# A change to a kernel

A Trainium2 kernel in Tile. Each change is traced through the code before it is run; then its result is given, and at the end why.

## The inputs

From the reference program:

~~~python
D_MODEL = 1024
BATCH = 1
SEQ = 256
DEPTH = 1
HEAD_DIM = 64
N_BRANCH = 4
BRANCH_WIDTH = D_MODEL // 2
SWA_HEADS = BRANCH_WIDTH // HEAD_DIM
SWA_KV_HEADS = SWA_HEADS // 4
SWA_WINDOW = 128
SWA_BLOCK = 128
CONV_CH = BRANCH_WIDTH
CONV_WIDTH = 31
FOX_HEADS = BRANCH_WIDTH // HEAD_DIM
FOX_QBLOCK = 128
FOX_FGATE_BIAS = 3.0
MOBA_HEADS = BRANCH_WIDTH // HEAD_DIM
MOBA_BLOCK = 256
MOBA_TOPK = 3
MOBA_QCHUNK = 128
D_FF = 2816
FFN_CONV_WIDTH = 3
REL_BUCKETS = 32
REL_MAX_DIST = 128
N_BIAS_HEADS = SWA_HEADS + MOBA_HEADS
EPS = 1e-6
NEG = -1e30
IN_SIZES = (
    SWA_HEADS * HEAD_DIM, SWA_KV_HEADS * HEAD_DIM, SWA_KV_HEADS * HEAD_DIM,
    2 * CONV_CH,
    FOX_HEADS * HEAD_DIM, FOX_HEADS * HEAD_DIM, FOX_HEADS * HEAD_DIM, FOX_HEADS,
    MOBA_HEADS * HEAD_DIM, MOBA_HEADS * HEAD_DIM, MOBA_HEADS * HEAD_DIM,
    N_BRANCH * D_MODEL,
)
D_IN = sum(IN_SIZES)
IN_SPLITS = tuple(int(s) for s in np.cumsum(IN_SIZES)[:-1])
CHUNK = 64
Q_BLOCK = 128
X_HEADS = 4
def setup_inputs(seed=0):
    out = dict(first_inputs(seed))
    for name, value in second_inputs(seed + 1).items():
        if name != "x":
            out[name + "_2"] = value
    return out
def setup_inputs(seed=0):
    import zlib
    import numpy as np
    out = dict(_drawn_inputs(seed))
    spreads = {}
    factors = {'sinks': 3.907,
     'lambda_k2_2': 3.256,
     'xattn_norm_g_2': 5.12,
     'mem_norm_g_2': 5.295,
     'b_gu_2': 47.185,
     'b_down_2': 54.216,
     'final_norm_g_2': 7.928,
     'ffn_norm_g_2': 6.332,
     'b_router_2': 8.0}
    for name, (base, spread) in spreads.items():
        noise = np.random.default_rng([zlib.crc32(name.encode()), seed]).standard_normal(out[name].shape)
        drawn = base * np.exp(spread * noise) if base else spread * noise
        out[name] = __import__('jax').numpy.asarray(drawn.astype(out[name].dtype))
    for name, factor in factors.items():
        out[name] = (out[name] * factor).astype(out[name].dtype)
    return out
~~~

## The kernel

This version passes the check below. Parts that the changes do not touch are left out, as marked.

~~~python
import math
from contextlib import ExitStack, contextmanager
import numpy as np
import concourse.bass as bass
import concourse.tile as tile
from concourse import mybir
from concourse._compat import with_exitstack
from concourse.masks import make_identity
F32 = mybir.dt.float32
F32R = mybir.dt.float32r
BF16 = mybir.dt.bfloat16
I32 = mybir.dt.int32
U32 = mybir.dt.uint32
AF = mybir.ActivationFunctionType
ALU = mybir.AluOpType
AX = mybir.AxisListType
PSUM = bass.MemoryType.PSUM
NEG = -1e30
P = 128
T = 256
D = 1024
DFF = 2816
NFC = DFF // P
NE = 32
# ... lines 25 to 31 stand in the diff
    large = 16 + (np.log(np.maximum(d, 1) / 16) / math.log(8) * 16).astype(np.int64)
    b = np.where(d < 16, d, np.minimum(large, 31))
    return [int(np.argmax(b == i)) for i in range(32)] + [T]
@with_exitstack
def kernel_body(ctx: ExitStack, tc: tile.TileContext, A, out, probe=None, stop=None):
    nc = tc.nc
    V, S, G, PE = nc.vector, nc.scalar, nc.gpsimd, nc.tensor
    ld = nc.sync.dma_start
    ldc = nc.sync.dma_start
    def stopped(n):
        return stop is not None and stop == n
    def pr(name, ap):
        if probe and name in probe:
            ld(probe[name], ap)
    last = {}
    def mark():
        return dict(last)
    @contextmanager
    def behind(m):
        with ExitStack() as es:
            for ins in m.values():
                es.enter_context(tc.issue_after(ins.ins))
            yield
    const = ctx.enter_context(tc.tile_pool(name="const", reuse_waits="tile", bufs=1))
    rawp = ctx.enter_context(tc.tile_pool(name="raw", reuse_waits="tile", bufs=NRAW))
    rawx = ctx.enter_context(tc.tile_pool(name="raw_x", reuse_waits="tile", bufs=SLOTS.count("x")))
    bs_ = ctx.enter_context(ExitStack())
    splitp = bs_.enter_context(tc.tile_pool(name="split", reuse_waits="tile", bufs=3))
    be = ctx.enter_context(ExitStack())
    pn = be.enter_context(tc.tile_pool(name="pn", reuse_waits="tile", bufs=1))
    b0 = ctx.enter_context(ExitStack())
    small = b0.enter_context(tc.tile_pool(name="small0", reuse_waits="tile", bufs=2))
    pst = {}
    def psum_phase(name, **tags):
        if "es" in pst:
            pst["es"].close()
        pst["es"] = ctx.enter_context(ExitStack())
        pst["pool"] = pst["es"].enter_context(tc.tile_pool(name=f"ps_{name}", reuse_waits="tile", bufs=1, space=PSUM))
        pst["tags"] = tags
    def ps(name, tag="mm"):
        return pst["pool"].tile([P, 512], F32, tag=tag, name=name, bufs=pst["tags"][tag])
    psum_phase("b1", mm=3, sc=2, tr=2, y=1)
# ... lines 74 to 76 left out
    G.memset(nhalf, -0.5)
    cmask = small.tile([P, T], F32, name="cmask", bufs=1)
    G.memset(cmask, 0.0)
    G.affine_select(out=cmask[:, P:], in_=cmask[:, P:], pattern=[[-1, P]], compare_op=ALU.is_ge,
# ... lines 81 to 83 left out
    G.memset(tri, 1.0)
    G.affine_select(out=tri[:, :P], in_=tri[:, :P], pattern=[[1, P]], compare_op=ALU.is_ge,
                    fill=0.0, base=0, channel_multiplier=-1)
    def warm(n, tag):
        pw = ps(f"warm{rawc[0]}", tag)
        rawc[0] += 1
        for _ in range(n):
            PE.matmul(pw[:, :P], nhalf[:, 0:1].to_broadcast([P, P]), nhalf[:, 0:1].to_broadcast([P, P]),
# ... lines 92 to 94 left out
    x_t = const.tile([P, 2, D], F32, name="x_t")
    for b in range(2):
        ld(x_t[:, b, :], A["x"][0, b * P:(b + 1) * P, :])
# ... lines 98 to 131 left out
    def raw_tile(shape, pieces):
        rawc[0] += 1
        t = rawp.tile(shape, F32, tag="raw", name=f"raw{rawc[0]}")
        for dst, src in pieces(t):
            last["R"] = ld(dst, src)
# ... lines 137 to 139 left out
    def split(src, shape, eng=None):
        rawc[0] += 1
        hi = splitp.tile(shape, F32R, tag="wh", name=f"wh{rawc[0]}")
        lo = splitp.tile(shape, F32R, tag="wl", name=f"wl{rawc[0]}")
        S.copy(hi, src)
        last["lo"] = (eng or V).tensor_sub(lo, src, hi.bitcast(F32))
        return hi, lo
    def mm3_f(o, w, act, nk, first=True, last=True):
        (wh, wl), (ah, al) = w, act
        for k in range(nk):
            PE.matmul(o, wh[:, k, :], ah[:, k, :], start=first and k == 0, stop=False)
            PE.matmul(o, wh[:, k, :], al[:, k, :], start=False, stop=False)
            PE.matmul(o, wl[:, k, :], ah[:, k, :], start=False, stop=last and k == nk - 1)
    def mm3_t(o, act, k, w, j, first, last):
# ... lines 154 to 156 left out
        PE.matmul(o, al[:, k, :], wh[:, j, :], start=False, stop=last)
    def hilo(hi, lo, src, scale=None):
        if scale is None:
            S.copy(hi, src)
            r = V.tensor_sub(lo, src, hi.bitcast(F32))
        else:
            S.activation(hi, src, AF.Copy if isinstance(scale, float) else AF.Identity, scale=scale)
            r = V.scalar_tensor_tensor(lo, src, scale, hi.bitcast(F32), op0=ALU.mult, op1=ALU.subtract)
# ... lines 165 to 194 left out
    def rstd_of(ss, n, eps, w=1):
        r = small.tile([P, w], F32, tag="rstd", name=f"rstd{rawc[0]}", bufs=4)
        rawc[0] += 1
        V.tensor_scalar(r, ss, 1.0 / n, eps, op0=ALU.mult, op1=ALU.add)
        G.tensor_tensor(r, r, nhalf[:, :w], op=ALU.pow)
        return r
    def sums(name):
        return small.tile([P, 2, 2], F32, tag="ss", name=f"{name}_ss", bufs=2)
    def sq(ss, junk, src, h, b, eng=None):
        if eng is V:
            V.scalar_tensor_tensor(junk, src, 1.0 / D, src, op0=ALU.mult, op1=ALU.mult, accum_out=ss[:, h, b:b + 1])
        else:
            S.activation(junk, src, AF.Square, scale=1.0 / 32, accum_out=ss[:, h, b:b + 1])
    def half(h):
        return slice(h * 512, (h + 1) * 512)
    def rstd2(ss, eps, r):
        V.scalar_tensor_tensor(r, ss[:, 0, :], eps, ss[:, 1, :], op0=ALU.add, op1=ALU.add)
        G.tensor_tensor(r, r, nhalf[:, :2], op=ALU.pow)
        return r
    def small_r(name):
        return small.tile([P, 2], F32, tag="rs2", name=f"{name}_r", bufs=2)
    def scaled(xs, src, r):
        for h in range(2):
            for b in range(2):
                V.tensor_scalar(xs[:, b, half(h)], src[:, b, half(h)], r[:, b:b + 1], None, op0=ALU.mult)
# ... lines 220 to 228 left out
    def to_f(dst, src, g, name, part=(0, 1, 2, 3), pstag="tr"):
        for c2 in part:
            pt = turn(src, c2, name, pstag)
            for i in range(2):
                c = 2 * c2 + i
                r = hilo(dst[0][:, c, :], dst[1][:, c, :], pt[:, i * T:(i + 1) * T], scale=g[:, c:c + 1])
        return r
    b1 = b0
    p1 = b1.enter_context(tc.tile_pool(name="b1", reuse_waits="tile", bufs=1))
    w_in = A["w_in"][0]
    xs = pn.tile([P, 2, D], F32, tag="xs", name="h1_xs", bufs=1)
    ss = sums("h1")
    for b in range(2):
        for h in range(2):
            sq(ss, xs[:, b, half(h)], x_t[:, b, half(h)], h, b, V if h else S)
    scaled(xs, x_t, rstd2(ss, 1e-6, small_r("h1")))
    hact = f_pair(pn, "h1")
    h1_last = {"V": to_f(hact, xs, vec["ln1"], "h1")}
# ... lines 247 to 249 left out
    def rel_bias():
        frev = p1.tile([16, NJ], F32, tag="xln", name="frev")
        starts = bucket_starts()
        for b in range(32):
            j0, j1 = T - starts[b + 1], T - starts[b]
            G.tensor_copy(frev[:, j0:j1], rbt[:, b:b + 1].to_broadcast([16, j1 - j0]))
        G.memset(frev[:, T:], NEG)
        G.memset(frev[0:8, 0:P], NEG)
        return frev
    def scr_steps():
        with behind({"R": last["R"]}):
            ld(scr1, frev)
        yield
        with behind({"R": last["R"]}):
            ld(scr, scr1.unsqueeze(1).to_broadcast([16, P, NJ]))
        yield
    def toeplitz(name, h0):
        t = pn.tile([P, 8, T], F32, tag="t8", name=name, bufs=2)
        with behind({"R": last["R"]}):
# ... lines 269 to 273 left out
    G.memset(hconv[:, :, 0:30], 0.0)
    def taps(c, on_v):
        def first():
            (V if on_v else G).tensor_scalar(convo[:, c, :], hconv[:, c, 0:T], vec["conv_w"][:, c:c + 1],
                                             vec["conv_b"][:, c:c + 1], op0=ALU.mult, op1=ALU.add)
        yield first
        for k in range(1, 31):
            def tap(k=k):
                w = vec["conv_w"][:, k * 4 + c:k * 4 + c + 1]
                if on_v:
                    V.scalar_tensor_tensor(convo[:, c, :], hconv[:, c, k:k + T], w, convo[:, c, :],
                                           op0=ALU.mult, op1=ALU.add)
                else:
                    if not prod:
                        prod.append(p1.tile([P, T + 272], F32, tag="xln", name="prod"))
                    G.tensor_scalar(prod[0][:, :T], hconv[:, c, k:k + T], w, 0.0, op0=ALU.mult, op1=ALU.add)
                    G.tensor_add(convo[:, c, :], convo[:, c, :], prod[0][:, :T])
# ... lines 291 to 301 left out
    def ub_chunks():
        nonlocal frev, scr_step
        for c in range(0, 4, 1):
# ... lines 305 to 307 left out
            ua = split(t[:, :, 0, :], [P, 8, P], None if c else G)
            pa = ps(f"ub_a{c}")
            mm3_f(pa[:, :T], ua, hact, 8)
            ug = split(t[:, :, 1, :], [P, 8, P], None if c else G)
            if c == 0:
                with behind({"lo": last["lo"]}):
# ... lines 314 to 318 left out
            S.activation(th, pg[:, :T], AF.Tanh, scale=0.5)
            V.scalar_tensor_tensor(hconv[:, c, 30:], th, 1.0, pa[:, :T], op0=ALU.add, op1=ALU.mult)
# ... lines 321 to 334 left out
    for g0, g1 in ((0, 388), (388, 774), (774, 1160)):
        n = g1 - g0
        po = [ps(f"tg{g0}_{b}") for b in range(2)]
        for k0 in range(0, 8, 4):
            def pieces(t):
                r = []
                for d0, w, s0 in tcols:
                    a, b = max(d0, g0), min(d0 + w, g1)
                    if a < b:
                        src = w_in[k0 * P:(k0 + 4) * P, s0 + a - d0:s0 + b - d0]
                        r.append((t[:, :, a - g0:b - g0], src.rearrange("(k p) c -> p k c", p=P)))
# ... lines 346 to 359 left out
        for b in range(2):
            for a, z in ((g0, min(NA, g1)), (max(g0, NA), g1)):
                if a < z:
                    S.copy(vcols(b, a, z - a), po[b][:, a - g0:z - g0])
    def qk_group(name, col0, n, scale_n):
        t = pn.tile([P, n, T], F32, tag="k8", name=name, bufs=2)
        for c, u in enumerate(f_units(w_in, col0, n)):
            po = ps(f"{name}{c}")
            mm3_f(po[:, :T], u, hact, 8)
            S.activation(t[:, c, :], po[:, :T], AF.Copy, scale=0.125 if c < scale_n else 1.0)
            fill(4)
        return t
    def swa_qk():
        t = pn.tile([P, 5, T], F32, tag="k8", name="swaqk", bufs=2)
        tr = [raw_tile([P, 8, 2, P], lambda t_: [
            (t_[:, :, 0, :], kview(w_in, slice(h * P, (h + 1) * P))),
            (t_[:, :, 1, :], kview(w_in, slice((h + 2) * P, (h + 3) * P)))]) for h in range(2)]
        for c in range(4):
# ... lines 378 to 382 left out
            S.activation(t[:, c, :], po[:, :T], AF.Copy, scale=0.125)
            fill(4)
        for u in f_units(w_in, 512, 1):
            po = ps("swak")
            mm3_f(po[:, :T], u, hact, 8)
            S.copy(t[:, 4, :], po[:, :T])
            fill(4)
        return t
    def attention(name, qk, kchunk, vcol, bias, sink=None, extra=None, cq=None):
        yh = p1.tile([P, 4, T], F32R, tag="yh", name=f"{name}_yh", bufs=3)
        yl = p1.tile([P, 4, T], F32R, tag="yl", name=f"{name}_yl", bufs=3)
        for p in range(4):
# ... lines 395 to 397 left out
            for b in (1, 0):
                n = (b + 1) * P
                sc = [ps(f"{name}s{p}{b}{j}", "sc") for j in range(2)]
                for j in range(2):
                    PE.matmul(sc[j][:, :n], qk[j * 64:(j + 1) * 64, p, b * P:(b + 1) * P],
                              qk[j * 64:(j + 1) * 64, kchunk(p), 0:n], start=True, stop=extra is None)
                for j in range(2):
                    if extra is not None:
# ... lines 406 to 408 left out
                    V.tensor_tensor_reduce(out=nl[:, :n], in0=sc[j][:, :n], in1=bias(p, j)[:, T - n:],
                                           scale=-1.0, scalar=sink[0](p, j) if sink else 3.0e38,
                                           op0=ALU.add, op1=ALU.min, accum_out=nm[:, i:i + 1])
                    eb = nm[:, i:i + 1]
                    if cq is not None:
# ... lines 414 to 418 left out
                    S.activation(pm[:, :n], nl[:, :n], AF.Exp, bias=eb, scale=-1.0,
                                 accum_out=den[:, i:i + 1])
                    pt_[j, b] = pm
            if sink is not None:
# ... lines 423 to 429 left out
            for j in range(2):
# ... lines 431 to 439 left out
                S.copy(pts, ptr[:, :384])
# ... lines 441 to 460 left out
    v5 = load_vecs("v5", [("attn", r128(A["attn_norm_g_2"]), 8), ("xattn", r128(A["xattn_norm_g_2"]), 8),
# ... lines 462 to 464 left out
                     ("last", A["final_norm_g_2"].rearrange("(c p) -> c p", p=P), 8)])
# ... lines 466 to 473 left out
    V.tensor_scalar(ab, ab, 1.0, None, op0=ALU.add)
    S.activation(lg, ab, AF.Ln)
    V.tensor_scalar(y0, y0, 0.0, None, op0=ALU.min)
# ... lines 477 to 486 left out
    G.memset(nlr, 0.0)
    G.memset(pick, 0.0)
    for q in range(3):
        rows_ = slice(32 * q, 32 * q + 8)
        G.tensor_copy(pick[rows_, :], ident[rows_, rows_])
        for b in range(2):
            G.tensor_copy(nlr[:, b, rows_], nlf[:, b * 8:(b + 1) * 8])
# ... lines 494 to 504 left out
    def fox_extra(sc, p, j, b):
        h = 2 * p + j
        n = (b + 1) * P
        PE.matmul(sc[:, :n], pick[:72, h:h + 1].to_broadcast([72, P]), crow[:72, :n], start=False, stop=True)
# ... lines 509 to 515 left out
    merged = pn.tile([P, 8, T], F32, tag="xs", name="merged", bufs=1)
    def gate_proj(n, y, first):
        gu = f_units(w_in, 4872 + n * D, 8)
        wb = A["w_br"][0, n]
        for d2 in range(4):
            cols = slice(d2 * T, (d2 + 1) * T)
            for i in range(2):
# ... lines 523 to 527 left out
                S.activation(tg, pg[:, :T], AF.Tanh, scale=0.5, bias=vec["b_gate"][:, n * 8 + d:n * 8 + d + 1])
# ... lines 529 to 540 left out
                if first:
                    V.scalar_tensor_tensor(merged[:, d, :], tg, 1.0, pp[:, :T], op0=ALU.add, op1=ALU.mult)
                else:
                    V.scalar_tensor_tensor(tg, tg, 1.0, pp[:, :T], op0=ALU.add, op1=ALU.mult)
                    G.tensor_add(merged[:, d, :], merged[:, d, :], tg)
# ... lines 546 to 559 left out
    for b in range(2):
# ... lines 561 to 565 left out
        V.bn_stats(out=bs, in_=pt)
        V.bn_aggr(out=mv, in_=bs)
        r = rstd_of(mv[:, 1:2], 1.0, 1e-6)
        V.tensor_scalar(xln[:, b, :], pt, mv[:, 0:1], r, op0=ALU.subtract, op1=ALU.mult)
    yb = (p1.tile([P, 4, T], F32R, tag="yh", name="yb_h", bufs=3),
          p1.tile([P, 4, T], F32R, tag="yl", name="yb_l", bufs=3))
    for c in range(4):
# ... lines 573 to 576 left out
        S.activation(hb, pt[:, :T], AF.Identity, scale=vec["cln_g"][:, c:c + 1], bias=vec["cln_b"][:, c:c + 1])
        th = small.tile([P, T], F32, tag="th", name=f"clth{c}")
        S.activation(th, hb, AF.Tanh)
        V.scalar_tensor_tensor(hb, th, 1.0, hb, op0=ALU.add, op1=ALU.mult)
# ... lines 581 to 583 left out
    mem_t = p1.tile([P, 2, D], F32, tag="memt", name="mem_t")
    for b in range(2):
        ld(mem_t[:, b, :], A["mem_2"][0, b * P:(b + 1) * P, :])
    mj = p1.tile([P, D], F32, tag="convo", name="mj")
    ss = sums("hm")
    for b in range(2):
        for h in range(2):
            sq(ss, mj[:, half(h)], mem_t[:, b, half(h)], h, b, V if h else S)
# ... lines 592 to 595 left out
    mv_ = pn.tile([P, 2, D], F32, tag="k8", name="mv_", bufs=2)
    wkv = A["w_ckv_2"][0]
    def mem_k_units():
        for c, u in enumerate(f_units(wkv, 0, 8)):
            po = ps(f"mk{c}")
            mm3_f(po[:, :T], u, hm, 8)
            S.copy(mk[:, c, :], po[:, :T])
            yield
    def mem_v(h):
        return dense_steps(hm, wkv, D + h * 512, 512, 8,
                           lambda b, po: S.copy(mv_[:, b, h * 512:(h + 1) * 512], po))
# ... lines 607 to 609 left out
    def go(g, n=99):
        for _ in range(n):
            if next(g, g) is g:
# ... lines 613 to 618 left out
    for c in range(8):
        hilo(mg[0][:, c, :], mg[1][:, c, :], merged[:, c, :], scale=0.5)
    def add_x(h, ss, junk=None):
        def f(b, po):
            V.tensor_add(x_t[:, b, half(h)], po, x_t[:, b, half(h)])
            sq(ss, ps(f"jk{rawc[0]}", "y") if junk is None else junk[:, b, half(h)], x_t[:, b, half(h)], h, b)
        return f
    xs = pn.tile([P, 2, D], F32, tag="xs", name="h2_xs", bufs=1)
    ss = sums("h2")
    for h in range(2):
        dense_t(mg, A["w_out"][0], h * 512, 512, 8, add_x(h, ss, xs))
    scaled(xs, x_t, rstd2(ss, 1e-6, small_r("h2")))
    pr("xm", x_t)
# ... lines 632 to 638 left out
    small = b2.enter_context(tc.tile_pool(name="small2", reuse_waits="tile", bufs=2))
    h2 = f_pair(pn, "h2")
    to_f(h2, xs, vec["ln2"], "h2", pstag="da")
    go(mem_v(0))
    gb = p2.tile([P, D], F32, name="fg")
    ldc(gb, A["final_g"].unsqueeze(0).broadcast_to([P, D]))
    gb_2 = p2.tile([P, D], F32, name="fg2")
# ... lines 646 to 652 left out
    def rotary_and_lambda():
# ... lines 654 to 665 left out
        for nm, quarter in (("sin", 0.0), ("cos", 0.25)):
            kk = p2.tile([P, 2, 8], F32, name=f"rk_{nm}")
            rr = const.tile([P, 2, 8], F32, name=f"rr_{nm}")
            V.tensor_scalar(kk, ang, 1.0 / (2 * math.pi), quarter, op0=ALU.mult, op1=ALU.add)
            V.tensor_scalar(kk, kk, MAGIC, None, op0=ALU.add)
            V.tensor_scalar(kk, kk, MAGIC, None, op0=ALU.subtract)
            V.scalar_tensor_tensor(rr, kk, -C1, ang, op0=ALU.mult, op1=ALU.add)
            V.scalar_tensor_tensor(rr, kk, -C2, rr, op0=ALU.mult, op1=ALU.add)
            V.scalar_tensor_tensor(rr, kk, -C3, rr, op0=ALU.mult, op1=ALU.add)
            V.tensor_scalar(rr, rr, quarter * 2 * math.pi, 3.1415925, op0=ALU.add, op1=ALU.min)
            V.tensor_scalar(rr, rr, -3.1415925, None, op0=ALU.max)
            S.activation(rr, rr, AF.Sin)
            sc_.append(rr)
# ... lines 679 to 684 left out
        V.tensor_scalar(ls[:, 2:3], ls[:, 2:3], LAM_INIT, None, op0=ALU.subtract)
# ... lines 686 to 688 left out
    iota_s = const.tile([P, CAP], F32, name="iota_s")
# ... lines 690 to 692 left out
    def expert_constants():
        ld(wr, A["w_router_2"][0].rearrange("(k p) e -> p k e", p=P))
        ld(brt, A["b_router_2"].broadcast_to([P, NE]))
        G.iota(iota_e, pattern=[[1, NE]], base=0, channel_multiplier=0, allow_small_or_imprecise_dtypes=True)
        G.iota(iota_s, pattern=[[1, CAP]], base=1, channel_multiplier=0, allow_small_or_imprecise_dtypes=True)
# ... lines 698 to 702 left out
        bg_raw = p2.tile([NE, 2 * D], F32, name="bg_raw")
# ... lines 704 to 711 left out
    def ff_conv(u, cc, name):
# ... lines 713 to 715 left out
        last["S"] = S.activation(o, po[:, :T], AF.Identity, scale=vec["fw2"][:, cc:cc + 1],
                                 bias=vec["fb"][:, cc:cc + 1])
        for tap, sh in (("fw1", 1), ("fw0", 2)):
            last["V"] = V.scalar_tensor_tensor(o[:, sh:], po[:, :T - sh], vec[tap][:, cc:cc + 1], o[:, sh:],
                                               op0=ALU.mult, op1=ALU.add)
        return o
    def ff_down(c, act, wd):
        for h in range(2):
            for b in range(2):
                mm3_t(dacc[h][b], (act[0][:, :, b * P:(b + 1) * P], act[1][:, :, b * P:(b + 1) * P]), 0,
                      (wd[0][:, :, h * 512:(h + 1) * 512], wd[1][:, :, h * 512:(h + 1) * 512]), 0,
                      c == 0, c == NFC - 1)
    prev = None
    for c in range(NFC):
# ... lines 730 to 739 left out
        if c == 16:
            with behind(mark()):
                G.tensor_mul(gb_2, gb, gb)
# ... lines 743 to 746 left out
        V.scalar_tensor_tensor(g, th, 1.0, g, op0=ALU.add, op1=ALU.mult)
        last["G"] = G.tensor_mul(g, g, v)
        act = tuple(p2.tile([P, 1, T], F32R, tag=f"fa{q}", name=f"fa{q}{c}", bufs=3) for q in "hl")
        hilo(act[0][:, 0, :], act[1][:, 0, :], g)
        if c % 2 == 0:
            rd_ = raw_tile([P, 2, D], lambda t: [
# ... lines 753 to 755 left out
        prev = (c, act, split(rd_[:, c % 2:c % 2 + 1, :], [P, 1, D]))
# ... lines 757 to 759 left out
    xs = pn.tile([P, 2, D], F32, tag="xs", name="h3_xs", bufs=1)
# ... lines 761 to 763 left out
    for h in range(2):
        for b in range(2):
            V.tensor_add(x_t[:, b, half(h)], dacc[h][b], x_t[:, b, half(h)])
            sq(ss, xs[:, b, half(h)], x_t[:, b, half(h)], h, b)
    psum_phase("b3", mm=3, sc=2, tr=2, y=1)
    h3 = f_pair(pn, "h3")
    lo_end = to_f(h3, x_t, vec["fgattn"], "h3", pstag="sc")
    go(units, 1)
    with behind({"V": lo_end}):
        for h in range(2):
            for b in range(2):
                V.scalar_tensor_tensor(xs[:, b, half(h)], xs[:, b, half(h)], 1.0, gb_2[:, half(h)], op0=ALU.mult,
                                       op1=ALU.mult, accum_out=s2[:, h, b:b + 1])
    r1 = small_r("r1")
    V.scalar_tensor_tensor(r1, ss[:, 0, :], 1e-6, ss[:, 1, :], op0=ALU.add, op1=ALU.add)
    V.scalar_tensor_tensor(s2[:, 2, :], r1, 1e-5, s2[:, 0, :], op0=ALU.mult, op1=ALU.add)
    V.tensor_add(r12, s2[:, 2, :], s2[:, 1, :])
    G.tensor_tensor(r12, r12, nhalf[:, :2], op=ALU.pow)
    G.tensor_tensor(r1, r1, nhalf[:, :2], op=ALU.pow)
    for b in range(2):
        V.scalar_tensor_tensor(x_t[:, b, :], x_t[:, b, :], r1[:, b:b + 1], gb, op0=ALU.mult, op1=ALU.mult)
    pr("x1", x_t)
# ... lines 786 to 790 left out
    small = b3.enter_context(tc.tile_pool(name="small3", reuse_waits="tile", bufs=2))
# ... lines 792 to 797 left out
    G.memset(pa[:, :, 0:HP], 0.0)
    def pool_units():
# ... lines 800 to 805 left out
        S.copy(rall, pr_[:, :T])
# ... lines 807 to 811 left out
    qkt = pn.tile([P, 2, 16, 64], F32, tag="xs", name="qkt")
    qkT = p3.tile([P, 2, 4, T], F32, name="qkT")
    def turn_qk(w):
        for c2 in range(2):
# ... lines 816 to 821 left out
            S.activation(qkT[:, w, c2 * 2:c2 * 2 + 2, :].rearrange("p a t -> p (a t)"), pt, AF.Copy,
                         scale=0.125 if w == 0 else 1.0)
    def ev_qk(w):
        def ev(b, po):
            S.activation(qkt[:, b, w * 8:(w + 1) * 8, :].rearrange("p a d -> p (a d)"), po, AF.Copy,
                         scale=r12[:, b:b + 1])
            x1 = qkt[:, b, w * 8:(w + 1) * 8, 0:8]
            x2 = qkt[:, b, w * 8:(w + 1) * 8, 8:16]
            cb = cost[:, b, :].unsqueeze(1).to_broadcast([P, 8, 8])
            sb = sint[:, b, :].unsqueeze(1).to_broadcast([P, 8, 8])
# ... lines 832 to 846 left out
    vdd = dense_steps(h3, w2, 1536, 512, 8,
                      lambda b, po: S.activation(vd_[:, b, :], po, AF.Copy, scale=r12[:, b:b + 1]))
# ... lines 849 to 852 left out
    G.memset(dmask, 0.0)
    G.memset(dmask[0:64, P + 64:], NEG)
    mix = {}
    def softmax_rows(sc, n, mask, nm, den, name):
        nl = small.tile([P, T], F32, tag="nl", name=f"{name}nl", bufs=3)
        V.tensor_tensor_reduce(out=nl[:, :n], in0=sc, in1=mask, scale=-1.0, scalar=3.0e38,
                               op0=ALU.add, op1=ALU.min, accum_out=nm)
        pm = small.tile([P, T], F32, tag="pm", name=f"{name}pm", bufs=8)
        S.activation(pm[:, :n], nl[:, :n], AF.Exp, bias=nm, scale=-1.0, accum_out=den)
        return pm
    hd = [dict() for _ in range(4)]
    def d_scores(h):
# ... lines 865 to 880 left out
        for b in (1, 0):
# ... lines 882 to 884 left out
            V.scalar_tensor_tensor(p0[:, :n], p1_[:, :n], rd[:, 2 + b:3 + b], p0[:, :n], op0=ALU.mult,
                                   op1=ALU.add)
        hd[h]["p"] = pms
    def d_turn(h):
# ... lines 889 to 894 left out
        S.copy(pts, ptr[:, :384])
# ... lines 896 to 912 left out
    def d_out(h):
# ... lines 914 to 916 left out
        hilo(mix[0][:, 4 + h, :], mix[1][:, 4 + h, :], pt[:, :T], scale=vec["subln"])
    def pool_windows():
        ramp = small.tile([P, HP], F32, name="ramp", bufs=1)
        G.iota(ramp, pattern=[[1, HP]], base=1, channel_multiplier=0, allow_small_or_imprecise_dtypes=True)
        icnt = small.tile([P, 4, HP], F32, name="icnt", bufs=1)
        for g_ in range(4):
            V.tensor_scalar(icnt[:, g_, :], ramp, float(2 << g_), None, op0=ALU.min)
# ... lines 924 to 926 left out
        for g_ in range(4):
            sh = 1 << g_
            lo_ += sh
            V.tensor_add(dst[:, g_:, lo_:], src[:, g_:, lo_:], src[:, g_:, lo_ - sh:L - sh])
            V.scalar_tensor_tensor(pm_[:, g_, :], dst[:, g_, HP:], 1.0 / (2 << g_), pa[:, g_, HP:],
                                   op0=ALU.mult, op1=ALU.subtract)
            V.tensor_mul(icnt[:, g_, :], dst[:, g_, HP:2 * HP], icnt[:, g_, :])
            V.tensor_sub(pm_[:, g_, 0:HP], icnt[:, g_, :], pa[:, g_, HP:2 * HP])
            src, dst, other = dst, other, dst
    def pool_out():
        wp_raw = raw_tile([P, 4, P], lambda t: [(t, A["w_pool_2"][0].rearrange("g c d -> c g d"))])
        wp = split(wp_raw, [P, 4, P])
        for g_ in range(4):
            ah = small.tile([P, 1, T], F32R, tag="pah", name=f"pah{g_}")
            al = small.tile([P, 1, T], F32R, tag="pal", name=f"pal{g_}")
            hilo(ah[:, 0, :], al[:, 0, :], pm_[:, g_, :])
            po = ps(f"pp{g_}")
            mm3_f(po[:, :T], (wp[0][:, g_:g_ + 1, :], wp[1][:, g_:g_ + 1, :]), (ah, al), 1)
            hilo(mix[0][:, g_, :], mix[1][:, g_, :], po[:, :T], scale=vec["pscale"][:, g_:g_ + 1])
# ... lines 946 to 978 left out
    xs = pn.tile([P, 2, D], F32, tag="xs", name="h4_xs", bufs=1)
    ss = sums("h4")
    dense_t(mix, A["w_out_2"][0], 0, 512, 8, add_x(0, ss, xs))
    wo = dense_steps(mix, A["w_out_2"][0], 512, 512, 8, add_x(1, ss, xs))
    go(wo, 3)
    h4 = f_pair(pn, "h4", ("t8", "t8"), 2)
    to_f(h4, x_t, vec["xattn"], "h4", part=(0, 1))
    go(wo)
    r4 = rstd2(ss, 1e-5, const.tile([P, 2], F32, name="r4"))
    pr("x2", x_t)
# ... lines 989 to 993 left out
    small = b4.enter_context(tc.tile_pool(name="small4", reuse_waits="tile", bufs=2))
# ... lines 995 to 997 left out
    def cq_ev(c, po):
        S.activation(cq_[:, c, :], po[:, :T], AF.Copy, scale=1.0 / 16)
# ... lines 1000 to 1006 left out
    for c, u, po in first:
        mm3_f(po[:, :T], part_k(u, 0, 4), part_k(h4, 0, 4), 4, last=False)
    to_f(h4, x_t, vec["xattn"], "h4", part=(2, 3))
# ... lines 1010 to 1012 left out
    def c_scores(h):
# ... lines 1014 to 1016 left out
        for b in range(2):
# ... lines 1018 to 1024 left out
            S.activation(pm, sc[:, :T], AF.Exp, bias=nm[:, 2 + b:3 + b], scale=r4[:, b:b + 1],
# ... lines 1026 to 1028 left out
            pms.append(pm)
        hd[h]["p"] = pms
    def c_turn(h):
# ... lines 1032 to 1036 left out
        S.copy(pts, ptr)
# ... lines 1038 to 1063 left out
    c_values(2)
    c_turn(3)
    go(wo, 2)
    c_values(3)
    go(wo)
    wo = dense_steps(co, A["w_co_2"][0], 512, 512, 8, add_x(1, ss))
    go(wo, 3)
    hT = pn.tile([P, 8, T], F32, tag="xs", name="hT", bufs=1)
    def router_turn(part):
        for c2 in part:
            pt = turn(x_t, c2, "mt", "tr")
            for i in range(2):
                c = 2 * c2 + i
                if i == 0:
                    S.activation(hT[:, c, :], pt[:, i * T:(i + 1) * T], AF.Copy, scale=vec["ffn"][:, c:c + 1])
                else:
                    V.tensor_scalar(hT[:, c, :], pt[:, i * T:(i + 1) * T], vec["ffn"][:, c:c + 1], None,
                                    op0=ALU.mult)
    router_turn((0, 1))
    go(wo)
    router_turn((2, 3))
    pr("x3", x_t)
    lps = ps("lps", "y")
    for k in range(8):
        PE.matmul(lps[(k % 4) * NE:(k % 4 + 1) * NE, :T], wr[:, k, :], hT[:, k, :], start=k < 4, stop=k >= 4,
                  tile_position=(0, (k % 4) * NE))
    lsb = splitp.tile([P, T], F32, tag="wl", name="lsb")
    S.copy(lsb, lps[:, :T])
    lp2 = ps("lp2", "sc")
    for b in range(2):
        PE.matmul(lp2[:, b * NE:(b + 1) * NE], lsb[:, b * P:(b + 1) * P], ident4, start=True, stop=True)
    rm = rstd2(ss, 1e-5, const.tile([P, 2], F32, name="rm"))
    lg = const.tile([P, 2, NE], F32, name="lg_")
    for b in range(2):
        last["V"] = V.scalar_tensor_tensor(lg[:, b, :], lp2[:, b * NE:(b + 1) * NE], rm[:, b:b + 1], brt,
                                           op0=ALU.mult, op1=ALU.add)
    b4.close()
    if stopped("cross"):
        return
    be.close()
    bs_.close()
    psum_phase("moe", mm=3, sc=2, tr=2, y=1)
# ... lines 1106 to 1124 stand in the diff
    st_ = small.tile([P, 2, 8], F32, tag="st_", name="st_", bufs=1)
    for b in range(2):
        V.max(out=t8[:, b, :], in_=lg[:, b, :])
    V.tensor_scalar(st_[:, :, 4:5], t8[:, :, 0:1], -1.0, None, op0=ALU.mult)
    for b in range(2):
        V.max_index(i8[:, b, :], t8[:, b, :], lg[:, b, :])
# ... lines 1131 to 1137 stand in the diff
        V.tensor_tensor(oh[:, b], iota_e.unsqueeze(2).to_broadcast([P, NE, TOPK]),
                        fi[:, b, :].unsqueeze(1).to_broadcast([P, NE, TOPK]), op=ALU.is_equal)
    with nc.allow_low_precision(reason="0 or 1"):
        V.tensor_reduce(out=selb, in_=oh, axis=AX.X, op=ALU.add)
    pos_ps = ps("pos_ps", "y")
    PE.matmul(pos_ps[:, 0:NE], stri[:, :P], selb[:, 0, :], start=True, stop=True)
    PE.matmul(pos_ps[:, NE:2 * NE], stri[:, P:], selb[:, 0, :], start=True, stop=False)
    PE.matmul(pos_ps[:, NE:2 * NE], stri[:, :P], selb[:, 1, :], start=False, stop=True)
    pos1 = mp.tile([P, 2, NE], F32, name="pos1")
    V.scalar_tensor_tensor(pos1.rearrange("p b e -> p (b e)"), pos_ps[:, :2 * NE], 1.0,
                           selb.rearrange("p b e -> p (b e)"), op0=ALU.add, op1=ALU.mult)
    def gates():
        V.reciprocal(st_[:, :, 6:7], st_[:, :, 5:6])
        for b in range(2):
            V.tensor_scalar(st_[:, b, 0:TOPK], st_[:, b, 0:TOPK], st_[:, b, 6:7], None, op0=ALU.mult)
            V.tensor_tensor(oh[:, b], oh[:, b], st_[:, b, 0:TOPK].unsqueeze(1).to_broadcast([P, NE, TOPK]),
                            op=ALU.mult)
        V.tensor_reduce(out=gate, in_=oh, axis=AX.X, op=ALU.add)
        V.tensor_scalar(gateh, gate, 0.5, None, op0=ALU.mult)
    gateh = mp.tile([P, 2, NE], F32, name="gateh")
    cnt_i = mp.tile([P, NE + 1], I32, name="cnt_i")
    def counts():
        cnt_ps = ps("cnt_ps", "y")
        PE.matmul(cnt_ps[:, 0:NE], stri[:, P:], selb[:, 0, :], start=True, stop=False)
        PE.matmul(cnt_ps[:, 0:NE], stri[:, P:], selb[:, 1, :], start=False, stop=True)
        cmax = small.tile([P, 1], F32, tag="cmax", name="cmax", bufs=1)
        V.tensor_copy(cnt_i[:, 0:NE], cnt_ps[:, 0:NE])
        V.reduce_max(out=cmax, in_=cnt_ps[:, 0:NE], axis=AX.X)
        V.tensor_copy(cnt_i[:, NE:NE + 1], cmax)
    def add_b_down():
        bd_raw = small.tile([NE, D], F32, tag="gs", name="bd_raw", bufs=1)
        ldc(bd_raw, A["b_down_2"][0])
        gT = small.tile([NE, T], F32, tag="sgT", name="gT", bufs=1)
        pt = ps("gT_ps", "tr")
        for b in range(2):
            PE.transpose(pt[:NE, b * P:(b + 1) * P], gate[:, b, :], ident)
        V.tensor_copy(gT, pt[:NE, :T])
        for b in range(2):
            for h in range(2):
                po = ps(f"bd{b}{h}", "sc")
                sl = slice(h * 512, (h + 1) * 512)
                PE.matmul(po, gT[:, b * P:(b + 1) * P], bd_raw[:, sl], start=True, stop=True)
# ... lines 1180 to 1194 stand in the diff
        if xg is None:
            xg = small.tile([P, 8, n * CAP], F32, tag="xg", name=f"xg{name}", bufs=1)
# ... lines 1197 to 1206 stand in the diff
    slot = [0]
    def slot_tile():
        rawc[0] += 1
        pool = slots[SLOTS[slot[0] % len(SLOTS)]]
# ... lines 1211 to 1217 stand in the diff
            last["D"] = ld(t, src)
    def gu_piece(src, k, t):
        in_turn(t, src[k * P:(k + 1) * P, :])
        return t
    def dn_piece(src, k, t):
        t = t.rearrange("p (k c) -> p k c", k=2)
        in_turn(t, src[2 * k * P:(2 * k + 2) * P, :].rearrange("(k p) c -> p k c", p=P))
        return t
    def load_gu(src):
        return [gu_piece(src, k, slot_tile()) for k in range(8)].__getitem__
    def load_dn(src, halves=False):
        w = [dn_piece(src, k, slot_tile()) for k in range(4 - halves)]
        if halves:
            t = slot_tile().rearrange("p (k c) -> p k c", k=2)
            for i in range(2):
                ld(t[:, i, :], src[(6 + i) * P:(7 + i) * P, :])
            w.append(t)
        return w.__getitem__
    def gu_product(wt, xg, col, name, chunk=None):
        pgu = [ps(f"gu{name}_{n}") for n in range(2)]
        if chunk:
            chunk(0)
        for k in range(8):
            if chunk and k < 7:
                chunk(k + 1)
            w = wt(k)
            for n in range(2):
                for cg in range(2):
                    PE.matmul(pgu[n][cg * CAP:(cg + 1) * CAP, :], xg[:, k, col:col + CAP],
                              w[:, cg * D + n * 512:cg * D + (n + 1) * 512], start=k == 0, stop=k == 7)
        return pgu
    def gu_out(pgu, name):
        gs = small.tile([P, D], F32, tag="gs", name=f"gs{name}", bufs=1)
        for n in range(2):
            S.copy(gs[:, n * 512:(n + 1) * 512], pgu[n])
        return gs
    def swiglu(gs, bcol, name, into=None):
        pts = []
        for h in range(2):
            pt = ps(f"gt{name}_{h}", "tr")
# ... lines 1258 to 1269 stand in the diff
                            bcol[:, 8 + 4 * h:12 + 4 * h].unsqueeze(2).to_broadcast([P, 4, CAP]), op=ALU.add)
            V.tensor_scalar(g_, g_, 7.0, None, op0=ALU.min)
            V.tensor_scalar(u_, u_, 7.0, -7.0, op0=ALU.min, op1=ALU.max)
# ... lines 1273 to 1281 stand in the diff
                w = wt(k // 2)
# ... lines 1283 to 1289 stand in the diff
        pt = ps(f"sg{name}", "tr")
        for b in range(2):
            PE.transpose(pt[:, b * P:(b + 1) * P], sg[:, b, :], ident)
        sgT = small.tile([P, T], F32, tag="sgT", name=f"sgT{name}", bufs=1)
        S.copy(sgT, pt[:, :T])
        return sgT
    def scatter(y, sg, name):
        sgT = turn_gates(sg, name)
        for b in range(2):
            po = [ps(f"sc{name}{b}{h}", "sc") for h in range(2)]
            for h in range(2):
                PE.matmul(po[h], sgT[h * CAP:(h + 1) * CAP, b * P:(b + 1) * P], y[h * CAP:(h + 1) * CAP, :],
# ... lines 1302 to 1308 stand in the diff
        chunk = None
        if o == 0:
            st["S"] = one_hot(pos1[:, :, e:e + GR], GR, f"g{g}")
            st["xg"], chunk = gather(st["S"], GR, f"g{g}")
        st["S", e] = st["S"][:, :, o, :]
        return gu_product(load_gu(w_gu[e]), st["xg"], o * CAP, f"e{e}", chunk)
    def back(e, hh):
        y = dn_product(load_dn(w_dn2[e]), hh, f"e{e}")
        scatter(y, gated(st["S", e], gateh[:, :, e], f"e{e}"), f"e{e}")
    gu = front(0)
    with behind({"V": last["V"]}):
        gates()
    def overflow():
        most = nc.values_load(cnt_i[0:1, NE:NE + 1], min_val=0, max_val=T)
        with tc.If(most > CAP):
            with tc.For_i(0, NE, 1) as e:
                ne = nc.values_load(cnt_i[0:1, bass.ds(e, 1)], min_val=0, max_val=T)
                with tc.If(ne > CAP):
                    pgc = small.tile([P, 2, 2], F32, tag="pgc", name="pgc", bufs=1)
                    pc, gc = pgc[:, :, 0:1], pgc[:, :, 1:2]
                    bc = small.tile([P, 16], F32, tag="bc", name="bc", bufs=1)
                    V.tensor_copy(pc, pos1[:, :, bass.ds(e, 1)])
                    V.tensor_copy(gc, gateh[:, :, bass.ds(e, 1)])
                    V.tensor_copy(bc, bgu[:, :, bass.ds(e, 1)].rearrange("p c o -> p (c o)"))
# ... lines 1333 to 1339 stand in the diff
                        V.tensor_scalar(pc, pc, float(CAP), None, op0=ALU.subtract)
                        s_ = one_hot(pc, 1, f"o{blk}", os_)
                        _, chunk = gather(s_, 1, f"o{blk}", oxg)
                        wg = w_gu[bass.ds(e, 1)].rearrange("o k c -> (o k) c")
# ... lines 1344 to 1350 stand in the diff
        gu = front(e + 1)
        back(e, hh)
        if e == 12:
            with behind({"V": last["V"]}):
                counts()
                add_b_down()
# ... lines 1357 to 1363 stand in the diff
        for c in range(4):
            PE.matmul(pt[:, c * P:(c + 1) * P], vec["last"][:, 4 * h + c:4 * h + c + 1].to_broadcast([P, P]), ident,
                      start=True, stop=True)
        S.copy(gb2[:, half(h)], pt)
    overflow()
    h1 = work[:, :512].rearrange("p (h c s) -> p h c s", h=2, c=4)
    acc = [[None, None], [None, None]]
    def to_psum(b, h):
        acc[b][h] = ps(f"acc{b}{h}", "mm" if b else "sc")
        PE.matmul(acc[b][h], ident, x_t[:, b, half(h)], start=True, stop=False)
    for b, h in ((0, 0), (0, 1), (1, 0)):
        to_psum(b, h)
    def to_acc(y, sgT, b, h, stop):
        PE.matmul(acc[b][h], sgT[h * CAP:(h + 1) * CAP, b * P:(b + 1) * P], y[h * CAP:(h + 1) * CAP, :],
                  start=False, stop=stop)
    sgT = turn_gates(gated(st["S"][:, :, e0 % GR, :], gateh[:, :, e0], f"e{e0}"), f"e{e0}")
    y = dn_product(wd0, h0, f"e{e0}")
    for b, h in ((0, 0), (0, 1), (1, 0)):
        to_acc(y, sgT, b, h, False)
    gs = gu_out(gu_product(wg1, st["xg"], (e1 % GR) * CAP, f"e{e1}"), f"e{e1}")
    h1 = swiglu(gs, bgu[:, :, e1], f"e{e1}", into=[h1[:, h] for h in range(2)])
    to_psum(1, 1)
    to_acc(y, sgT, 1, 1, False)
    sgT = turn_gates(gated(st["S"][:, :, e1 % GR, :], gateh[:, :, e1], f"e{e1}"), f"e{e1}")
    y = dn_product(wd1, h1, f"e{e1}")
    ssl = mp.tile([P, 3, 2], F32, name="ssl")
    junk = small.tile([P, D], F32, tag="gs", name="jk", bufs=1)
    for b in range(2):
        for h in range(2):
            to_acc(y, sgT, b, h, True)
            sq(ssl, junk[:, half(h)], acc[b][h], h, b)
        r = ssl[:, 2, b:b + 1]
        V.scalar_tensor_tensor(r, ssl[:, 0, b:b + 1], 1e-5, ssl[:, 1, b:b + 1], op0=ALU.add, op1=ALU.add)
        G.tensor_tensor(r, r, nhalf[:, :1], op=ALU.pow)
        for h in range(2):
            V.scalar_tensor_tensor(x_t[:, b, half(h)], acc[b][h], r, gb2[:, half(h)], op0=ALU.mult, op1=ALU.mult)
            ld(out[0, b * P:(b + 1) * P, half(h)], x_t[:, b, half(h)])
_INS = ['x', 'ln1_g', 'w_in', 'b_gate', 'b_fgate', 'sinks', 'conv_w', 'conv_b', 'conv_ln_g', 'conv_ln_b', 'w_br',
        'w_out', 'ln2_g', 'w_up', 'ffn_conv_w', 'ffn_conv_b', 'w_down', 'rel_bias', 'final_g', 'positions_2',
        'mem_2', 'attn_norm_g_2', 'w_in_2', 'w_pool_2', 'pool_scale_2', 'lambda_q1_2', 'lambda_k1_2',
        'lambda_q2_2', 'lambda_k2_2', 'subln_g_2', 'w_out_2', 'xattn_norm_g_2', 'mem_norm_g_2', 'w_cq_2',
        'w_ckv_2', 'w_co_2', 'ffn_norm_g_2', 'w_router_2', 'b_router_2', 'w_gu_2', 'b_gu_2', 'w_down_2',
        'b_down_2', 'final_norm_g_2']
def kernel(**inputs):
# ... lines 1408 to 1420 left out
    o = nc.dram_tensor("out_0_dram", (1, T, D), F32, kind="ExternalOutput").ap()
# ... lines 1422 to 1425 left out
~~~

## The check

Each version is built for the chip and then run in the instruction-level simulator with its race detector on. The run must end, and the outputs must be finite and agree with the reference within bounds. A version can fail by a data race, a semaphore race, a deadlock, NaN or inf, wrong values, a read of memory that it has not written, or a refusal by the build. The simulator fills memory that was never written with NaN and refuses most reads of bytes that still belong to an earlier tile. Tile gives a tile its slot at its first write; tiles of one tag take their slots in the order in which the code first writes them, while other ready work may be reordered; a deadlock over slots is found when the kernel is built. The race detector takes semaphore waits and drains, with what follows from them, as order. Queue order serves between TensorE's matmuls and transposes, except in the row-tile case below; on another engine it does not order a compute instruction's write after an earlier compute instruction's read, whatever the distance. It also counts as data races, when nothing orders them, two engines on one PSUM bank and 32-partition quadrant, reads included; two matmuls from different row tiles of one tiling mode into one bank and quadrant; and two Pool instructions in which different Q7 cores both read or both write the same 16 partitions, the cores being counted from each operand's start partition. A wait on an engine's compute instruction covers its earlier compute instructions. Most reads of SBUF or PSUM bytes last written under another tensor's name are refused, padding included.

## Change 1, to the kernel above

~~~diff
--- before.py
+++ after.py
@@ -25,7 +25,7 @@
 TOPK = 4
 CAP = 64
 NRAW = 6
-SLOTS = "xxtttttppplplbbaappzz"
+SLOTS = "xxtttttppplplbbaappzznn"
 LAM_INIT = 0.8 - 0.6 * math.exp(0.0)
 def bucket_starts():
     d = np.arange(T)
@@ -1106,19 +1106,19 @@
     mp = ctx.enter_context(tc.tile_pool(name="moe", reuse_waits="tile", bufs=1))
     small = ctx.enter_context(tc.tile_pool(name="msmall", reuse_waits="tile", bufs=2))
     slots = {c: ctx.enter_context(tc.tile_pool(name=f"raw_{c}", reuse_waits="tile", bufs=SLOTS.count(c)))
-             for c in "zalbt"}
+             for c in "nzalbt"}
     slots["p"], slots["x"] = rawp, rawx
     w_gu, w_dn2 = A["w_gu_2"][0], A["w_down_2"][0]
-    xsh = mp.tile([P, 2, D], F32R, name="xsh")
-    xsl = mp.tile([P, 2, D], F32R, name="xsl")
-    for b in range(2):
-        S.activation(xsh[:, b, :], x_t[:, b, :], AF.Copy, scale=rm[:, b:b + 1])
-        if b:
-            V.scalar_tensor_tensor(xsl[:, b, :], x_t[:, b, :], rm[:, b:b + 1], xsh[:, b, :].bitcast(F32),
-                                   op0=ALU.mult, op1=ALU.subtract)
-        else:
-            G.tensor_scalar(xsl[:, b, :], x_t[:, b, :], rm[:, b:b + 1], 0.0, op0=ALU.mult, op1=ALU.add)
-            G.tensor_tensor(xsl[:, b, :], xsl[:, b, :].bitcast(F32), xsh[:, b, :].bitcast(F32), op=ALU.subtract)
+    xsp = [mp.tile([P, 2, D], BF16, name=f"xs{i}") for i in range(3)]
+    xr = small.tile([P, D], F32, tag="gs", name="xr", bufs=1)
+    for h in range(2):
+        for b in range(2):
+            hi, mid, lo = (t[:, b, half(h)] for t in xsp)
+            S.activation(hi, x_t[:, b, half(h)], AF.Copy, scale=rm[:, b:b + 1])
+            V.scalar_tensor_tensor(xr[:, half(b)], x_t[:, b, half(h)], rm[:, b:b + 1], hi, op0=ALU.mult,
+                                   op1=ALU.subtract)
+            S.copy(mid, xr[:, half(b)])
+            G.tensor_tensor(lo, xr[:, half(b)], mid, op=ALU.subtract)
     t8 = small.tile([P, 2, 8], F32, tag="t8s", name="t8s", bufs=1)
     i8 = small.tile([P, 2, 8], U32, tag="i8s", name="i8s", bufs=1)
     fi = small.tile([P, 2, TOPK], F32, tag="fi", name="fi", bufs=1)
@@ -1131,7 +1131,7 @@
         S.activation(st_[:, b, 0:TOPK], t8[:, b, 0:TOPK], AF.Exp, bias=st_[:, b, 4:5],
                      accum_out=st_[:, b, 5:6])
     V.tensor_copy(fi, i8[:, :, 0:TOPK])
-    oh = small.tile([P, 2, NE, TOPK], F32, tag="SG", name="oh")
+    oh = small.tile([P, 2, NE, TOPK], F32, tag="SG", name="oh", bufs=1)
     selb = mp.tile([P, 2, NE], BF16, name="selb")
     gate = mp.tile([P, 2, NE], F32, name="gate")
     for b in range(2):
@@ -1180,15 +1180,15 @@
                 V.tensor_add(x_t[:, b, sl], po, x_t[:, b, sl])
     def one_hot(pos_cols, n, name, s_=None):
         if s_ is None:
-            s_ = small.tile([P, 2, n, CAP], F32R, tag="S_", name=f"S{name}")
+            s_ = small.tile([P, 2, n, CAP], BF16, tag="S_", name=f"S{name}")
         io = iota_s.unsqueeze(1).to_broadcast([P, n, CAP])
         for b in range(2):
             last["V"] = V.tensor_tensor(s_[:, b], io, pos_cols[:, b, :].unsqueeze(2).to_broadcast([P, n, CAP]),
                                         op=ALU.is_equal)
         return s_
     def gated(s_, gate_col, name):
-        sg = small.tile([P, 2, 2, CAP], F32, tag="SG", name=f"SG{name}")
-        V.tensor_tensor(sg, s_.bitcast(F32).unsqueeze(2).to_broadcast([P, 2, 2, CAP]),
+        sg = small.tile([P, 2, 2, CAP], F32, tag="SG", name=f"SG{name}", bufs=1)
+        V.tensor_tensor(sg, s_.unsqueeze(2).to_broadcast([P, 2, 2, CAP]),
                         gate_col.unsqueeze(2).unsqueeze(3).to_broadcast([P, 2, 2, CAP]), op=ALU.mult)
         return sg.rearrange("p b q s -> p b (q s)")
     def gather(s_, n, name, xg=None):
@@ -1197,10 +1197,10 @@
         def chunk(c):
             po = ps(f"xg{name}_{c}", "sc")
             i = 0
-            for part in (xsh, xsl):
+            for part in xsp:
                 for b in range(2):
                     PE.matmul(po[:, :n * CAP], part[:, b, c * P:(c + 1) * P],
-                              s_[:, b].rearrange("p n s -> p (n s)"), start=i == 0, stop=i == 3)
+                              s_[:, b].rearrange("p n s -> p (n s)"), start=i == 0, stop=i == 5)
                     i += 1
             S.activation(xg[:, c, :], po[:, :n * CAP], AF.Copy, scale=vec["ffn"][:, c:c + 1])
         return xg, chunk
@@ -1211,7 +1211,7 @@
         slot[0] += 1
         return pool.tile([P, 2 * D], F32, tag="raw", name=f"raw{rawc[0]}")
     def in_turn(t, src):
-        if "D" in last and slot[0] < 32:
+        if "D" in last and slot[0] < 34:
             with behind({"D": last["D"]}):
                 last["D"] = ld(t, src)
         else:
@@ -1258,12 +1258,14 @@
             for c in range(4):
                 PE.transpose(pt[:, c * P:(c + 1) * P], gs[:, (4 * h + c) * P:(4 * h + c + 1) * P], ident)
             pts.append(pt)
-        hh = []
+        if into is None:
+            u_ = small.tile([P, 512], F32, tag="uy", name=f"u_{name}", bufs=1)
+            into = [u_[:, 256 * h:256 * (h + 1)].rearrange("p (c s) -> p c s", c=4) for h in range(2)]
         for h in range(2):
             pv = pts[h].rearrange("p (c q s) -> p c q s", c=4, q=2)
-            g_ = small.tile([P, 4, CAP], F32, tag="g_", name=f"g_{name}{h}", bufs=1)
-            u_ = into[h] if into else small.tile([P, 4, CAP], F32, tag="u_", name=f"u_{name}{h}", bufs=2)
-            t_ = small.tile([P, 4, CAP], F32, tag="tt_", name=f"tt_{name}{h}", bufs=1)
+            g_, t_ = (gs[:, 512 * h + 256 * i:512 * h + 256 * (i + 1)].rearrange("p (c s) -> p c s", c=4)
+                      for i in range(2))
+            u_ = into[h]
             V.tensor_tensor(g_, pv[:, :, 0, :],
                             bcol[:, 4 * h:4 * h + 4].unsqueeze(2).to_broadcast([P, 4, CAP]), op=ALU.add)
             V.tensor_tensor(u_, pv[:, :, 1, :],
@@ -1273,9 +1275,8 @@
             S.activation(t_, g_, AF.Tanh, scale=0.851)
             V.scalar_tensor_tensor(u_, u_, 1.0, g_, op0=ALU.add, op1=ALU.mult)
             V.scalar_tensor_tensor(u_, t_, 1.0, u_, op0=ALU.add, op1=ALU.mult)
-            hh.append(u_)
-        return hh
-    def dn_product(wt, hh, name):
+        return into
+    def dn_product(wt, hh, name, y=None):
         po = ps(f"dn{name}", "y")
         for k in range(8):
             if k % 2 == 0:
@@ -1283,7 +1284,8 @@
             for cg in range(2):
                 PE.matmul(po[cg * CAP:(cg + 1) * CAP, :], hh[k // 4][:, k % 4, :],
                           w[:, k % 2, cg * 512:(cg + 1) * 512], start=k == 0, stop=k == 7)
-        y = small.tile([P, 512], F32, tag="y_", name=f"y{name}", bufs=1)
+        if y is None:
+            y = small.tile([P, 512], F32, tag="uy", name=f"y{name}", bufs=1)
         S.copy(y, po)
         return y
     def turn_gates(sg, name):
@@ -1302,7 +1304,7 @@
                           start=True, stop=True)
             for h in range(2):
                 last["V"] = V.tensor_add(x_t[:, b, half(h)], po[h], x_t[:, b, half(h)])
-    GR = 4
+    GR = 2
     st = {}
     def front(e):
         g, o = divmod(e, GR)
@@ -1333,7 +1335,7 @@
                     wsl = [rawp.tile([P, 2 * D], F32, tag="raw", name=f"wsl{i}") for i in range(2)]
                     oxg = work[:, :D // 2].rearrange("p (c s) -> p c s", c=8)
                     ou = work[:, D // 2:D].rearrange("p (h c s) -> p h c s", h=2, c=4)
-                    os_ = small.tile([P, 2, 1, CAP], F32R, tag="S_", name="os_")
+                    os_ = small.tile([P, 2, 1, CAP], BF16, tag="S_", name="os_")
                     def piece(f, src):
                         return lambda k: f(src, k, wsl[k % 2])
                     for blk in range(1, T // CAP):
@@ -1344,7 +1346,7 @@
                         wd = w_dn2[bass.ds(e, 1)].rearrange("o k c -> (o k) c")
                         g0 = gu_out(gu_product(piece(gu_piece, wg), oxg, 0, f"o{blk}", chunk), f"o{blk}")
                         hh = swiglu(g0, bc, f"o{blk}", into=[ou[:, h] for h in range(2)])
-                        y = dn_product(piece(dn_piece, wd), hh, f"o{blk}")
+                        y = dn_product(piece(dn_piece, wd), hh, f"o{blk}", work[:, :512])
                         scatter(y, gated(s_[:, :, 0, :], gc[:, :, 0], f"o{blk}"), f"o{blk}")
     for e in range(NE - 2):
         hh = swiglu(gu_out(gu, f"e{e}"), bgu[:, :, e], f"e{e}")
@@ -1357,7 +1359,7 @@
     e0, e1 = NE - 2, NE - 1
     h0 = swiglu(gu_out(gu, f"e{e0}"), bgu[:, :, e0], f"e{e0}")
     wd0, wg1, wd1 = load_dn(w_dn2[e0]), load_gu(w_gu[e1]), load_dn(w_dn2[e1], halves=True)
-    work = slots["t"].tile([P, 2 * D], F32, tag="raw", name="work")
+    work = slots["n"].tile([P, 2 * D], F32, tag="raw", name="work")
     gb2 = work[:, D:]
     for h in range(2):
         pt = ps(f"gb2_{h}", "tr")
~~~

### Trace

1. Hunks in order.
 - `SLOTS` gains "nn", so 21 entries become 23, and pool "n" (2 × 8 KiB) is new.
 - `xsh`/`xsl` (F32R) become three BF16 tiles `xsp`, with scratch `xr` on tag "gs".
 - `oh` gets bufs=1 on tag "SG".
 - `one_hot` writes BF16. `gated` drops the bitcast, and its SG gets bufs=1.
 - `chunk` loops over three parts and stops at i==5.
 - The `in_turn` limit goes from 32 to 34.
 - In `swiglu`, `g_` and `t_` become views of `gs`, and `u_` sits on tag "uy" (one buffer).
 - `dn_product` takes an optional `y`, otherwise "uy". `GR` goes from 4 to 2.
 - In overflow, `os_` is BF16 and y goes to `work[:, :512]`. `work` comes from pool "n".

2. Space, in bytes per partition.
 - Growth: two slots of 2·1024·4 = 8192, so 16384.
 - `xsh`+`xsl` were 16384 and `xsp` is 3·4096 = 12288, saving 4096.
 - S_ was 2·(2·4·64·4) = 4096 and is 2·(2·2·64·2) = 1024, saving 3072.
 - SG was 2·1024 and is 1024, saving 1024.
 - g_ 1024, u_ 2048, tt_ 1024 and y_ 2048 make 6144. "uy" is 2048, saving 4096.
 - xg was 8·256·4 = 8192 and is 4096, saving 4096.
 - Savings sum to 4096+3072+1024+4096+4096 = 16384. The net change is zero, and `xr` is 4096 bytes, the size "gs" already had. No growth over the passing version.

3. Do the three `xsp` tiles share one slot, since they carry no tag in a bufs=1 pool? `rr = const.tile(..., name=f"rr_{nm}")` is made twice in a bufs=1 pool without a tag, and both tiles stay live through `sc_.append(rr)`. A distinct `name` therefore gives a distinct tag; xs0, xs1 and xs2 are separate.

4. The split, traced for h=0, b=0. ACT writes hi = bf16(x·rm). Vector writes `xr[:, 0:512]` = x·rm − hi in F32. ACT writes mid, and Pool writes lo = bf16(xr − mid). For b=1 the other half of `xr` is used. At h=1, b=0, Vector rewrites `xr[:, 0:512]`, which ACT and Pool read earlier; both are recorded accesses of one tile, so waits are generated. All 2×2 pieces cover [2, 1024] in each part. Three 8-bit significands hold about 24 bits, so the gathered value stays near fp32. The operands are SBUF only, start at partition 0 and suit Pool. Each Q7 core touches its own 16 partitions. The Trainium skill's scalar-operand rule is met by F32 `rm`.

5. Is the gather product legal and exact? lhsT is BF16 [128,128], and rhs is BF16 [128, n·64] of 0 or 1, which BF16 holds exactly. The comparison inputs `iota_s` and `pos_cols` are F32. There are 3·2 = 6 matmuls, i = 0..5, with start at 0 and stop at 5: one complete group. The output has 128 columns at n=2, inside one bank. PSUM accumulates in fp32. No Vector accumulation into BF16 was added. `gated` reads BF16 and F32 into F32, which needs no bitcast.

6. GR=2. front(0) builds pos1 columns 0:2; front(1) takes o=1, column 64. front(2) builds S for group 1, and back(1) afterwards still reads `st["S", 1]`: two S_ buffers, two live groups. front(4) needs group 0's slot, last read in back(1), which is written earlier. xg has one buffer. front(2)'s chunk(0) write follows the last read by front(1)'s product. At the end front(30) gives divmod (15, 0) and builds 30:32; e1=31 uses (31 % 2)·64 = 64, the right half. In overflow `os_` needs one S_ slot: group 15 is live, and group 14 ended with back(29). Free.

7. SG with one buffer: `oh` is live until `gates()` finishes. Between `oh` and `gates()` only front(0) runs, and it takes no SG. back(0)'s `gated` comes after `gates()`. Each later SG is drained by its transposes in `turn_gates` before the next. No cycle.

8. The "gs" aliasing. Transposes for h=0 and h=1 both read `gs` before the second loop begins, since `pts` is filled first. For h=0, g_ is gs[0:256] and t_ gs[256:512]; for h=1 they are 512:768 and 768:1024. These writes follow PE reads of the same tile, tracked, and no transpose of this `gs` comes later. The holders of "gs" run xr, gs e0, …, gs e12, bd_raw, gs e13, …, junk. bd_raw is loaded after back(12), when gs e12 has had its last read in swiglu. It closes.

9. "uy" with one buffer. swiglu(e) writes u_ and the eight k steps of `dn_product` read it. `S.copy(y, po)` takes the slot after those matmuls, whose result it needs anyway. u_(e+1) waits for scatter(e), which is written earlier. Could overflow deadlock while h0 holds "uy"? There swiglu has `into=ou` and dn_product receives `work[:, :512]`, so "uy" is not requested. In the tail, y(e0) is last read by `to_acc(y, sgT, 1, 1, False)`, before dn_product(wd1) asks for the slot. h1 lies in `work`. No cycle.

10. `work[:, :512]` as y overlaps `oxg`. Within a block oxg is written by the gather and read by gu_product; y is written only after swiglu and dn_product, which depend on that product. The next block's gather rewrites it after scatter's reads. `ou` is 512:1024 and `gb2` is 1024:2048, both disjoint. y covers all 128 partitions through cg 0 and 1.

11. Slots. Loads total 32·12 = 384 = 16·23 + 16. Index 368 is position 0. wd0 takes 368–371, wg1 372–379 and wd1 380–383. The last "n" tiles are 366 and 367, dn pieces 2 and 3 of e=29, consumed by back(29), so `work` finds a free slot. The p positions are 7, 8, 9, 11, 17 and 18. The last cycle holds 375, 376, 377 and 379 live for wg1 across overflow, while 362 and 363 are gu pieces 6 and 7 of e=30, consumed in front(30). `wsl` needs exactly two, and exactly two are free. The pool dictionary has "n" from "nzalbt" plus p and x, so no letter is missing.

12. Load order: load index 23 waits for index 0, front(0) piece 0, which needs nothing later. The limit of 34 only adds edges from a load to an earlier load on the same queue, so it runs with program order; any slot that these loads reuse has its readers written before them, so here the edges close no cycle.

13. Weighing. The candidates were the space total, slot deadlock on "uy" or p during overflow, aliasing in `gs` and `work`, and precision of the gather. The riskiest new access is y written over `oxg` in `work` while h0 keeps "uy"; `y = dn_product(piece(dn_piece, wd), hh, f"o{blk}", work[:, :512])` closes it, since every read of oxg feeds that y. The p pool fits with none to spare. No fault was found; the forecast is that the version passes.

Verdict before the run: it passes the check (chance of passing: 89 in 100).

### Result

The version passed the check.

## Why change 1 passed

A near version deadlocked:

~~~text
DeadlockException: Deadlock detected!
Tile work_13455 (needed by I-13461, InstTensorCopy from kernel.py::1369) is waiting for a slot of tag 'raw' of pool 'raw_t' (bufs=5); all of that tag's slots are held by raw717_13426, raw718_13428, raw719_13430, raw720_13432, raw721_13434.
If the tiles on a line above must be live at the same time, raise bufs= for their tag or give some of them another tag.
  line 1424, in kernel: with _tile.TileContext(nc) as tc:
~~~

From that version to this one:

~~~diff
--- before.py
+++ after.py
@@ -1360,5 +1360,5 @@
     h0 = swiglu(gu_out(gu, f"e{e0}"), bgu[:, :, e0], f"e{e0}")
     wd0, wg1, wd1 = load_dn(w_dn2[e0]), load_gu(w_gu[e1]), load_dn(w_dn2[e1], halves=True)
-    work = slots["t"].tile([P, 2 * D], F32, tag="raw", name="work")
+    work = slots["n"].tile([P, 2 * D], F32, tag="raw", name="work")
     gb2 = work[:, D:]
     for h in range(2):
~~~

The easiest place to break was the slot for `work`. `load_dn(w_dn2[e0])`, `load_gu(w_gu[e1])` and `load_dn(w_dn2[e1], halves=True)` are written before it. All that they load is read only after `overflow()`, and `work` stays in use until the output.

With 23 letters in `SLOTS`, 368 loads come before them, and 368 = 16·23. `wd0` therefore starts at position 0, and loads 370 to 374 fall on the five "t" positions, 2 to 6. Loads 370 and 371 are the last two pieces of `wd0`, and 372 to 374 are the first three of `wg1`. Their matmuls come after the copy into `gb2`, a view of `work`. A sixth tile in pool "t" waits for readers that stand behind its own first write.

The near version's message shows this: `work_13455` waits on `raw_t` (bufs=5), held by raw717 to raw721, five consecutive loads. The one differing line moves `work` to `slots["n"]`. That pool's last weight tiles, 366 and 367, were consumed in `back(29)`, and the final 16 loads stop at position 15, short of "n" at 21 and 22.

Before the change, 21 letters gave 368 = 17·21 + 11. The final loads took only four "t" positions, and the fifth tile, load 363, had been consumed in `front(30)`. The deciding rule, that a tile waits until a slot of its tag is free, comes from the message.

The trace in hindsight. Step 11 decided it: its 384 loads, remainder 16 and free "n" tiles 366 and 367 all recount correctly. It did not say why pool "t" would fail: positions 2 to 6 hold loads 370 to 374. Step 13 ranked y over `oxg` as the riskiest access, while the near run broke on `work`'s slot. Step 2 also recounts: 16384 bytes added and 16384 saved. The result settles the space total, the slots for `work`, `wsl`, "uy", "gs", "SG" and "S_" at build, and the accuracy of the three-part BF16 gather on the checked inputs. Whether the `overflow()` branch ran is not shown, so its values at run time stay open. The chip is not run.

To carry over. When the length of a rotating slot string changes, recount modulo the new length which pool each final load takes, and check that any long-lived tile borrowed from one of those pools still finds a slot whose readers are written before its first write.
